# A change to a kernel

A Trainium2 kernel in raw Bass. Each change is traced through the code before it is run; then its result is given, and at the end why.

## The inputs

From the reference program:

~~~python
D_MODEL = 1024
BATCH = 1
SEQ = 256
DEPTH = 2
CHUNK = 64
N_MIXERS = 2
N_SB_LAYERS = (DEPTH + 1) // 2
N_RG_LAYERS = DEPTH // 2
SB_HEADS = 16
SB_HEAD_DIM = D_MODEL // SB_HEADS
Q_BLOCK = 128
RG_WIDTH = D_MODEL
RG_BLOCKS = 16
RG_BLOCK_DIM = RG_WIDTH // RG_BLOCKS
RG_CONV = 4
RG_C = 8.0
D_FF = 4 * D_MODEL
EPS = 1e-6
DEPTH_2 = 1
N_META = 16
CONV_CH = 512
CONV_KERNEL = 31
RWKV_WIDTH = 512
RWKV_HEAD = 64
RWKV_HEADS = RWKV_WIDTH // RWKV_HEAD
RANK_W = 64
RANK_A = 64
RANK_G = 128
N_BRANCH = 2
SHIFT_TOTAL = 3 * RWKV_WIDTH + RANK_W + RANK_A + RANK_G
IN_SPLITS = [CONV_CH, 2 * CONV_CH, 2 * CONV_CH + SHIFT_TOTAL]
IN_TOTAL = 2 * CONV_CH + SHIFT_TOTAL + N_BRANCH * D_MODEL
RWKV_SPLITS = [RWKV_WIDTH, 2 * RWKV_WIDTH, 3 * RWKV_WIDTH, 3 * RWKV_WIDTH + RANK_W, 3 * RWKV_WIDTH + RANK_W + RANK_A]
PEER_HEADS = 8
PEER_NKEYS = 128
PEER_EXPERTS = PEER_NKEYS * PEER_NKEYS
PEER_DHALF = 128
PEER_TOPK = 16
TOK_BLOCK = 256
RMS_EPS = 1e-6
LN_EPS = 1e-5
GN_EPS = 64e-5
def setup_inputs(seed=0):
    out = dict(first_inputs(seed))
    for name, value in second_inputs(seed + 1).items():
        if name != "x":
            out[name + "_2"] = value
    return out
def setup_inputs(seed=0):
    import zlib
    import numpy as np
    out = dict(_drawn_inputs(seed))
    spreads = {}
    factors = {'rg_conv_b': 2.675,
     'rg_b_a': 53.542,
     'rg_b_x': 25.585,
     'g_mix_2': 3.629,
     'conv_b_2': 28.884,
     'conv_ln_g_2': 40.568,
     'conv_ln_b_2': 43.136,
     'w_up_2': 6.665,
     'k_k_2': 18.789,
     'k_a_2': 3.194,
     'gn_g_2': 49.368,
     'gn_b_2': 47.184,
     'g_ffn_2': 25.792,
     'g_final_2': 31.603}
    for name, (base, spread) in spreads.items():
        noise = np.random.default_rng([zlib.crc32(name.encode()), seed]).standard_normal(out[name].shape)
        drawn = base * np.exp(spread * noise) if base else spread * noise
        out[name] = __import__('jax').numpy.asarray(drawn.astype(out[name].dtype))
    for name, factor in factors.items():
        out[name] = (out[name] * factor).astype(out[name].dtype)
    return out
~~~

## The kernel

This version passes the check below. Parts that the changes do not touch are left out, as marked.

~~~python
import math
import concourse.bass as bass
from concourse import mybir
from contextlib import ExitStack
F32 = mybir.dt.float32
U32 = mybir.dt.uint32
ALU = mybir.AluOpType
ACT = mybir.ActivationFunctionType
AX = mybir.AxisListType
P = 128
D = 1024
KT = D // P
SEQ = 256
META = 16
TOK = META + SEQ
FF = 4 * D
HEADS = 16
HD = 64
CONV = 4
CK = 31
RW = 512
RT = RW // P
RH = RW // HD
CH = 64
NCH = 5
WT = NCH * CH
PADC = CH - META
ZT = 14
PH = 8
NK = 128
TOPK = 16
SEL = PH * TOPK
EPS, LN_EPS, GN_EPS = 1e-6, 1e-5, 64e-5
DECAY = -math.exp(-0.5)
LEVELS = 6
RING = 4
SLOT = 2048
BANKS = 8
GR = 16
NEG = -3.0e38
N_ROW_DMAS = 27
class Plan:
    def __init__(self):
        self.n, self.at, self.uses = 0, {}, [0] * BANKS
    def add(self, name, bank=None):
        b = self.n % BANKS if bank is None else bank
        self.n += 1
        self.at[name] = (self.n, b, self.uses[b])
        self.uses[b] += 1
    def loop(self, name, rounds, banks, more=0):
        self.at[name] = (self.n, list(banks), [self.uses[b] for b in banks])
        self.n += rounds * (len(banks) + more)
        for b in banks:
            self.uses[b] += rounds
def make_plan():
    plan = Plan()
    for kt in range(KT):
# ... lines 58 to 74 left out
    for layer in range(2):
# ... lines 76 to 82 left out
                plan.add(f"rgo{m}")
        plan.add(f"ms{1 + 2 * layer}")
        plan.loop(f"up{layer}", 4, range(BANKS))
        plan.loop(f"down{layer}", 4, (0, 1), more=3)
    plan.add("ms4")
    plan.add("ms5")
    for m in range(ZT):
# ... lines 90 to 159 left out
SLOTS = {}
# ... lines 161 to 164 left out
    SLOTS[_name] = _at
    _at += _count
N_SLOTS = _at
RS_AT = {0: 1, 1: 2, 2: 3, 3: 4, 4: 5, 5: 6, "gn": 7, "ln": 8, 6: 9}
H_AT = {0: 0, 1: 1, 2: 2, 3: 3, 5: 4, 6: 5}
def make_release(plan):
    rel = {}
    def of(phase, *last_groups):
        for j, name in enumerate(last_groups):
            rel[SLOTS[phase] + j] = plan.at[name][0]
    of("qkv", "q1", "q3", "q5", "q7", "k1", "k3", "k5", "k7", "v0_1", "v1_1", "v2_1", "v3_1")
    of("wo", *[f"wo{m}" for m in (1, 3, 5, 7)])
    of("rg_in", *[f"rg{m}" for m in range(1, 2 * KT, 2)])
# ... lines 178 to 184 left out
    of("keys", "key3")
    of("w_q", *[f"pq{m}" for m in range(1, 2 * PH, 2)])
    for layer in range(2):
        for s in range(16):
            i, j = divmod(s, 4)
            rel[SLOTS[f"up{layer}"] + s] = plan.at[f"up{layer}"][0] + 8 * i + 2 * (j + 1)
            rel[SLOTS[f"down{layer}"] + s] = plan.at[f"down{layer}"][0] + 5 * i + (j + 1 if j < 3 else 5)
    return rel
def build(nc, x, norm_mix, norm_mlp, mlp_w1, mlp_w2, sb_w_qkv, sb_w_o, rg_w_in, rg_conv_w,
          rg_conv_b, rg_w_a, rg_b_a, rg_w_x, rg_b_x, rg_lambda, rg_w_o, norm_final, meta_tokens,
# ... lines 195 to 198 left out
    with ctx:
        def sb(name, shape, dt=F32):
            return ctx.enter_context(nc.sbuf_tensor(name, shape, dt))
        def sem(name):
            return ctx.enter_context(nc.semaphore(name))
        plan = make_plan()
        release = make_release(plan)
        bank = [ctx.enter_context(nc.psum_tensor(f"bank{b}", [P, 512], F32)) for b in range(BANKS)]
        wring = sb("wring", [P, RING, SLOT])
        xT = sb("xT", [P, KT, TOK])
        hT = sb("hT", [P, KT, TOK])
        sq = sb("sq", [P, KT, TOK])
        rs = sb("rs", [P, WT])
# ... lines 212 to 228 left out
        updown = sb("updown", [P, RW])
        gup = sb("gup", [P, RW])
        lamc = sb("lamc", [P, 5, KT])
        omka = sb("omka", [P, RT])
        pend = sb("pend", [P, RT, NCH])
        ARENA = 30000
        arena = sb("arena", [P, ARENA])
        def area(at, *shape):
            size = math.prod(shape)
            assert at + size <= ARENA, (at, shape)
            flat = arena[:, at:at + size]
            if len(shape) == 1:
                return flat
            if len(shape) == 2:
                return flat.rearrange("p (a b) -> p a b", b=shape[1])
            return flat.rearrange("p (a b c) -> p a b c", b=shape[1], c=shape[2])
# ... lines 245 to 247 left out
        qT, kT, V, oT = area(4096, KT, SEQ), area(6144, KT, SEQ), area(8192, 2, D), area(10240, KT, SEQ)
        lnz, sp, wexp = area(12288, 2, 384), area(13056, 2, 384), area(13824, 2, 384)
        mtmp = area(15000, P)
        uT, utmp = area(0, FF // P, SEQ), area(FF // P * SEQ, 2, SEQ)
        gate = area(8192, KT, SEQ)
        xraw = area(10240, KT, SEQ + CONV - 1)
        xc = area(12312, KT, SEQ)
        rS, iS, aS, tS, mS = (area(14360 + 2048 * j, KT, SEQ) for j in range(5))
        bd = area(24600, 2, KT, P)
        U = area(0, RT, CK - 1 + TOK)
# ... lines 258 to 269 left out
        GAB = area(10296, 2 * KT, SEQ)
# ... lines 271 to 295 left out
        def grow(j):
            if j < 8:
                return wring[:, j // 2, (j % 2) * D:(j % 2 + 1) * D]
            return g_arena[:, j - 8, :]
        consts_built, pool_chain, act_chain, dve_chain = map(sem, (
            "consts_built", "pool_chain", "act_chain", "dve_chain"))
        x_loaded, rows_loaded, bd_loaded, updown_loaded, gfin_loaded = map(sem, (
            "x_loaded", "rows_loaded", "bd_loaded", "updown_loaded", "gfin_loaded"))
        w_loaded = [sem(f"w_loaded{j}") for j in range(RING)]
        group_done = sem("group_done")
        bank_free = [sem(f"bank_free{b}") for b in range(BANKS)]
        x_ready, sq_ready, mean_ready, rs_ready, h_ready = map(sem, (
            "x_ready", "sq_ready", "mean_ready", "rs_ready", "h_ready"))
        lnz_ready, sp_ready, cum_done, w_ready, o_done, u_ready = map(sem, (
            "lnz_ready", "sp_ready", "cum_done", "w_ready", "o_done", "u_ready"))
        lam_ready, xc_ready, ri_ready, at_ready, m_ready, mroot_ready, y_ready = map(sem, (
            "lam_ready", "xc_ready", "ri_ready", "at_ready", "m_ready", "mroot_ready", "y_ready"))
        zf_ready, kks_ready, lw_ready, kkn_ready, ksq_ready, lp_ready, p_ready, rk_ready, kb_ready = map(sem, (
# ... lines 314 to 326 left out
        def norm_cols(j):
            return slice(0, TOK) if j == 5 else slice(META, TOK)
        real = slice(META, TOK)
        block = ctx.enter_context(nc.Block())
        def wait_group(eng, name):
            n, b, _ = plan.at[name]
            eng.wait_ge(group_done, n)
            return bank[b]
        def free(name):
            return bank_free[plan.at[name][1]]
        def wait_out(eng, *names):
            for name in names:
                _, b, used = plan.at[name]
                eng.wait_ge(bank_free[b], used + 1)
        @block.sync
        def _(sp_):
            def load(s, src, kt, cols):
                if s >= RING:
                    sp_.wait_ge(group_done, release[s - RING])
                dst = wring[:, s % RING, 0:kt * cols].rearrange("p (k n) -> p k n", n=cols)
                sp_.dma_start(dst, src).then_inc(w_loaded[s % RING], 16)
            def load_columns(name, w, c0, count):
                for j in range(count):
                    load(SLOTS[name] + j,
                         w.rearrange("(k p) n -> p k n", p=P)[:, :, c0 + 256 * j:c0 + 256 * (j + 1)], KT, 256)
            def loop_up(layer):
                s0, n0 = SLOTS[f"up{layer}"], plan.at[f"up{layer}"][0]
                w = mlp_w1[layer].rearrange("(k p) (r n) -> p k r n", p=P, n=256)
                with sp_.Fori(0, 4, 1) as i:
                    for j in range(4):
                        sp_.wait_ge(group_done, i * 8 + (n0 - 8 + 2 * (j + 1)))
                        sp_.dma_start(wring[:, (s0 + j) % RING, :].rearrange("p (k n) -> p k n", n=256),
                                      w[:, :, i * 4 + j, :]).then_inc(w_loaded[(s0 + j) % RING], 16)
            def loop_down(layer):
                s0, n0 = SLOTS[f"down{layer}"], plan.at[f"down{layer}"][0]
                w = mlp_w2[layer].rearrange("(q k p) (r n) -> q p k r n", p=P, k=KT, n=256)
                with sp_.Fori(0, 4, 1) as i:
                    for j in range(4):
                        sp_.wait_ge(group_done, i * 5 + (n0 - 5 + (j + 1 if j < 3 else 5)))
                        sp_.dma_start(wring[:, (s0 + j) % RING, :].rearrange("p (k n) -> p k n", n=256),
                                      w[j][:, :, i, :]).then_inc(w_loaded[(s0 + j) % RING], 16)
            load_columns("qkv", sb_w_qkv[0], 0, 12)
            load_columns("wo", sb_w_o[0], 0, 4)
            loop_up(0)
            loop_down(0)
            for j in range(8):
                c0 = (D if j < 4 else 0) + 256 * (j % 4)
                load(SLOTS["rg_in"] + j, rg_w_in[0].rearrange("(k p) n -> p k n", p=P)[:, :, c0:c0 + 256], KT, 256)
            load_columns("rg_o", rg_w_o[0], 0, 4)
            loop_up(1)
            loop_down(1)
            load_columns("w_rwkv", w_in[0], 1024, 7)
            load_columns("w_conv", w_in[0], 0, 4)
            load_columns("w_gate", w_in[0], 1024 + 1792, 8)
            for name, w in (("rwkv_out", w_rwkv_out), ("conv_out", w_conv_out)):
                for j in range(2):
                    load(SLOTS[name] + j,
                         w[0].rearrange("(k p) n -> p k n", p=P)[:, :, 512 * j:512 * (j + 1)], RT, 512)
            load_columns("wo2", w_o2[0], 0, 4)
            load(SLOTS["keys"], sub_keys[0].rearrange("h c n d -> n (h c) d"), 2 * PH, NK)
            load_columns("w_q", w_q[0], 0, 8)
            for tt in range(2):
                sp_.wait_ge(fin_ready, tt + 1)
                sp_.dma_start(out[0, tt * P:(tt + 1) * P, :], yacc).then_inc(out_written, 16)
            sp_.wait_ge(out_written, 32)
        @block.gpsimd
        def _(pool):
            chain = [0]
            def link(ins):
                chain[0] += 1
                ins.then_inc(pool_chain, 1)
                pool.wait_ge(pool_chain, chain[0])
            g = nc.gpsimd
            def keep(t, pattern, base, mult, fill=0.0):
                link(g.affine_select(out=t, in_=t, compare_op=ALU.is_ge, fill=fill, base=base,
                                     pattern=pattern, channel_multiplier=mult))
# ... lines 403 to 418 left out
            def diagonal(dst, make):
                make()
                link(g.tensor_copy(dst[0:CH], mtmp[0:CH, 0:CH]))
                link(g.tensor_copy(dst[CH:P], mtmp[CH:P, CH:P]))
            def tri(step, base, mult):
                def make():
                    link(g.memset(mtmp, 1.0))
                    keep(mtmp, [[step, P]], base, mult)
                return make
# ... lines 428 to 436 left out
                def block_ts():
                    link(g.memset(mtmp, 1.0))
                    m4 = mtmp.rearrange("p (m h j) -> p m h j", h=2, j=b)
                    keep(m4, [[-2 * b, nb], [-P, 2], [0, b]], -b, 1)
                    keep(m4, [[2 * b, nb], [0, 2], [0, b]], 2 * b - 1, -1)
                def block_st():
                    link(g.memset(mtmp, 1.0))
                    m4 = mtmp.rearrange("p (m h j) -> p m h j", h=2, j=b)
                    keep(m4, [[-2 * b, nb], [P, 2], [0, b]], -P, 1)
                    keep(m4, [[2 * b, nb], [0, 2], [0, b]], b - 1, -1)
# ... lines 447 to 450 left out
            g.iota(io16[:], [[1, TOPK]], base=0, channel_multiplier=0,
                   allow_small_or_imprecise_dtypes=True).then_inc(io_ready, 1)
            pool.sem_inc(consts_built, 1)
            link(g.memset(bd, 0.0))
            for s_, w in ((0, rg_w_a), (1, rg_w_x)):
                wv = w[0].rearrange("(k two) i j -> two i k j", two=2)
                for half in range(2):
                    pool.dma_start(bd[half * HD:(half + 1) * HD, s_, :, half * HD:(half + 1) * HD],
                                   wv[half]).then_inc(bd_loaded, 16)
            pool.dma_start(updown[0:64, :], w_up[0]).then_inc(updown_loaded, 16)
            pool.dma_start(updown[64:128, :], a_up[0]).then_inc(updown_loaded, 16)
            pool.dma_start(gup[:], g_up[0]).then_inc(updown_loaded, 16)
            for tt in range(2):
                for which, table in ((0, expert_u), (1, expert_v)):
                    first = (2 * tt + which) * (SEL // GR)
                    if which == 0:
                        pool.wait_ge(eidx_ready, tt + 1)
                    with pool.Fori(0, SEL // GR // 2, 1) as i:
                        for half in range(2):
                            r16 = i * (2 * GR) + (first + half) * GR
                            pool.wait_ge(rows_free, r16 + 1)
                            pool.sem_inc(slot_seen, 1)
                            g.tensor_copy(eix[half][:], eidx[:, tt, bass.ds(i * (2 * GR) + half * GR, GR)]
# ... lines 474 to 483 left out
        def _(act):
            chain = [0]
            a = nc.scalar
            def link(ins):
                chain[0] += 1
                ins.then_inc(act_chain, 1)
                act.wait_ge(act_chain, chain[0])
            act.dma_start(xnat, x[0].rearrange("(t p) n -> p t n", p=P)).then_inc(x_loaded, 16)
            act.dma_start(metanat[0:META, :], meta_tokens).then_inc(x_loaded, 16)
            def row(t, at, v, r):
                act.dma_start(rows[at:at + r, t, :], v.rearrange("(r p) -> r p", p=P)).then_inc(rows_loaded, 16)
# ... lines 495 to 503 left out
                                     r_k[0].rearrange("h n -> (h n)"), gn_g[0], gn_b[0])):
                row(2, v * RT, src, RT)
            row(2, 10 * RT, mu_shift[0], ZT)
            def norm(j):
                c = norm_cols(j)
                for kt in range(KT):
                    act.wait_ge(x_ready, KT * j + kt + 1)
                    a.activation(sq[:, kt, c], xT[:, kt, c], ACT.Square).then_inc(sq_ready, 1)
                act.wait_ge(mean_ready, j + 1)
                n = c.stop - c.start
                a.activation(rs[:, 0:n], rtmp[:, 0:n], ACT.Sqrt).then_inc(rs_ready, 1)
            norm(0)
            for m in range(KT):
                pb = wait_group(act, f"q{m}")
                a.activation(qT[:, m, :], pb[:, 0:SEQ], ACT.Copy, scale=HD ** -0.5).then_inc(free(f"q{m}"), 1)
            a.preload_act_table_set("natural_log_exp_and_others")
            for i in range(HEADS + 1):
# ... lines 521 to 528 left out
                if i >= 1:
                    h = i - 1
                    act.wait_ge(cum_done, h + 1)
                    if h >= 2:
                        if h % 2:
                            wait_group(act, f"o{(h - 2) // 2}")
                        else:
                            act.wait_ge(o_done, h // 2)
                    a.activation(wexp[:, h % 2, :], bank[plan.at[f"z{h}"][1]][:, 0:384],
                                 ACT.Exp).then_inc(free(f"z{h}"), 1)
            norm(1)
            wait_out(act, "par")
            lam = par[:, 12 * KT:13 * KT]
            link(a.activation(lamc[:, 0, :], lam, ACT.Abs))
# ... lines 543 to 562 left out
                a.activation(tS[:, m, :], rS[:, m, :], ACT.Tanh, scale=lamc[:, 3, m:m + 1]).then_inc(at_ready, 1)
            act.wait_ge(m_ready, 1)
            a.activation(mS, mS, ACT.Sqrt).then_inc(mroot_ready, 1)
            norm(3)
            norm(4)
            norm(5)
            act.wait_ge(zf_ready, 1)
            for m in range(ZT):
                pb = wait_group(act, f"zr{m}")
                a.activation(zr[:, m, 1:], pb[:, 0:TOK], ACT.Copy).then_inc(free(f"zr{m}"), 1)
            for m in range(RT):
                pb = wait_group(act, f"val{m}")
# ... lines 575 to 653 left out
        def _(dve):
            chain = [0]
            v = nc.vector
            def link(ins):
                chain[0] += 1
                ins.then_inc(dve_chain, 1)
                dve.wait_ge(dve_chain, chain[0])
            def mark(ins):
                chain[0] += 1
                ins.then_inc(dve_chain, 1)
            def settle():
                dve.wait_ge(dve_chain, chain[0])
            def pc(i, m):
                return par[:, i * KT + m:i * KT + m + 1]
            def pr(i, m):
                return par[:, 256 + RT * i + m:257 + RT * i + m]
            def norm(j, gain, dst=hT):
                c = norm_cols(j)
                n = c.stop - c.start
                pb = wait_group(dve, f"ms{j}")
                link(v.tensor_scalar(rtmp[:, 0:n], pb[:, 0:n], EPS, None, ALU.add))
                link(v.reciprocal(rtmp[:, 0:n], rtmp[:, 0:n]))
                dve.sem_inc(free(f"ms{j}"), 1)
                dve.sem_inc(mean_ready, 1)
                dve.wait_ge(rs_ready, RS_AT[j])
                for kt in range(KT):
                    ins = v.scalar_tensor_tensor(dst[:, kt, c], xT[:, kt, c], pc(gain, kt), rs[:, 0:n],
                                                 ALU.mult, ALU.mult)
                    ins.then_inc(h_ready if dst is hT else x_ready, 1)
            def residual(names):
                for kt, name in enumerate(names):
                    pb = wait_group(dve, name)
                    link(v.tensor_tensor(xT[:, kt, real], xT[:, kt, real], pb[:, 0:SEQ], ALU.add))
                    dve.sem_inc(free(name), 1)
                    dve.sem_inc(x_ready, 1)
            for kt in range(KT):
                pb = wait_group(dve, f"xT{kt}")
                link(v.tensor_copy(xT[:, kt, :], pb[:, 0:TOK]))
                dve.sem_inc(free(f"xT{kt}"), 1)
# ... lines 693 to 708 left out
            for i in range(HEADS + 3):
# ... lines 710 to 716 left out
                if 1 <= i <= HEADS:
                    h = i - 1
                    wait_out(dve, f"z{h}")
                    v.scalar_tensor_tensor(wexp[:, h % 2, :], wexp[:, h % 2, :], 2.0, attn_mask[:],
                                           ALU.min, ALU.mult).then_inc(w_ready, 1)
                if i >= 3 and i % 2 == 1:
                    q = (i - 3) // 2
                    pb = wait_group(dve, f"o{q}")
                    v.tensor_copy(oT[:, q, :], pb[:, 0:SEQ]).then_inc(free(f"o{q}"), 1)
            residual([f"wo{m}" for m in range(KT)])
            def mlp(layer):
                n0, banks, used = plan.at[f"up{layer}"]
                with dve.Fori(0, 4, 1) as i:
                    for j in range(BANKS):
                        dve.wait_ge(group_done, i * BANKS + (n0 + j + 1))
                        t = utmp[:, j % 2, :]
                        v.tensor_scalar(t, bank[banks[j]][:, 0:SEQ], 0.0, None,
                                        ALU.max).then_inc(bank_free[banks[j]], 1)
                        dve.wait_ge(bank_free[banks[j]], i + (used[j] + 1))
                        v.tensor_tensor(uT[:, i * BANKS + j, :], t, t, ALU.mult).then_inc(u_ready, 1)
                n0, banks, used = plan.at[f"down{layer}"]
                with dve.Fori(0, 4, 1) as i:
                    for j in range(2):
                        dve.wait_ge(group_done, i * 5 + (n0 + 3 + j + 1))
                        xs = xT[:, i * 2 + j, real]
                        v.tensor_tensor(xs, xs, bank[banks[j]][:, 0:SEQ], ALU.add).then_inc(x_ready, 1)
                        dve.wait_ge(x_ready, i * 2 + (KT * (2 + 2 * layer) + j + 1))
                        dve.sem_inc(bank_free[banks[j]], 1)
            norm(1, 2)
            mlp(0)
            dve.wait_ge(lam_ready, 1)
            link(v.tensor_scalar(lamc[:, 3, :], par[:, 12 * KT:13 * KT], -1.0, 0.0, ALU.mult, ALU.max))
# ... lines 749 to 773 left out
            settle()
            wait_out(dve, *[f"rg{KT + m}" for m in range(KT)])
            v.tensor_tensor(gate, gate, rS, ALU.mult).then_inc(y_ready, 1)
            residual([f"rgo{m}" for m in range(KT)])
            norm(3, 3)
            mlp(1)
            norm(4, 4, xT)
            v.memset(zf[:, :, 0:PADC], 0.0).then_inc(dve_chain, 1)
# ... lines 782 to 844 left out
            def chunks(t):
                return t.rearrange("p m (c j) -> p (m c) j", j=CH)
# ... lines 847 to 864 left out
            def block_of(dst, src, which, tt):
                n = CH if tt == 0 else P
                return v.tensor_tensor(dst[0:n, tt], src[0:n, tt],
                                       lvl[0:n, which, :].unsqueeze(1).broadcast_to([n, RH, CH]), ALU.mult)
# ... lines 869 to 1039 left out
            def share(tt):
                g3 = gsel[:, tt, :].rearrange("p (h s) -> p h s", s=TOPK)
                dve.wait_ge(gsel_exp, 4 * (tt + 1))
                link(v.tensor_reduce(psm, g3, AX.X, ALU.add))
                link(v.reciprocal(psm, psm))
                link(v.tensor_tensor(g3, g3, psm.unsqueeze(2).broadcast_to([P, PH, TOPK]), ALU.mult))
# ... lines 1046 to 1050 left out
            def dot_rounds(tt, r0, count):
                first = 2 * tt * (SEL // GR) + r0
                with dve.Fori(0, count, 1) as i:
                    for j in range(GR):
                        dve.wait_ge(row_loaded[j], i * 16 + 16 * (first + 1))
                        v.tensor_tensor_reduce(out=junk, in0=grow(j), in1=fnat[:, tt, :], scale=1.0, scalar=0.0,
                                               op0=ALU.mult, op1=ALU.add,
                                               accum_out=dot16[:, j:j + 1]).then_inc(rows_free, 1)
                        dve.wait_ge(rows_free, i * GR + (GR * (first + 1) + j + 1))
                    v.tensor_copy(dots[:, tt, bass.ds(i * GR + r0 * GR, GR)], dot16).then_inc(dot_saved, 1)
                    dve.wait_ge(dot_saved, i + (SEL // GR * tt + r0 + 1))
# ... lines 1062 to 1096 left out
        def _(pe):
            mm = nc.tensor.matmul
            def open_bank(name):
                _, b, used = plan.at[name]
                if used:
                    pe.wait_ge(bank_free[b], used)
                return bank[b]
            def transposed(dst, src, n):
                return nc.tensor.transpose(dst, src, ident[0:n, 0:n])
# ... lines 1106 to 1120 left out
            def norm(j):
                c = norm_cols(j)
                pb = open_bank(f"ms{j}")
                for kt in range(KT):
                    pe.wait_ge(sq_ready, KT * j + kt + 1)
                    last = mm(pb[:, 0:c.stop - c.start], mean_d[:], sq[:, kt, c], start=kt == 0, stop=kt == KT - 1)
                last.then_inc(group_done, 1)
            def slot(s, cols=256):
                pe.wait_ge(w_loaded[s % RING], 16 * (s // RING + 1))
                return wring[:, s % RING, :].rearrange("p (k n) -> p k n", n=cols)
            def project(names, s0, moving, kts, cols=256, ready=None):
                per = cols // P
                for g_, name in enumerate(names):
                    if g_ % per == 0:
                        w = slot(s0 + g_ // per, cols)
                    pb = open_bank(name)
                    for kt in range(kts):
                        if g_ == 0 and ready is not None:
                            pe.wait_ge(*ready(kt))
                        r = moving(kt)
                        last = mm(pb[:, 0:r.shape[-1]], w[:, kt, (g_ % per) * P:(g_ % per + 1) * P], r,
                                  start=kt == 0, stop=kt == kts - 1)
                    last.then_inc(group_done, 1)
            def h_real(kt):
                return hT[:, kt, real]
            def h_all(kt):
                return hT[:, kt, :]
            def h_wait(j):
                return lambda kt: (h_ready, KT * H_AT[j] + kt + 1)
# ... lines 1150 to 1162 left out
            for i in range(HEADS + 2):
# ... lines 1164 to 1177 left out
                if i >= 2:
# ... lines 1179 to 1186 left out
                    last = mm(o_[:, P:256], V[:, 1, h * HD:(h + 1) * HD], wexp[:, h % 2, 256:384],
                              start=False, stop=True)
                    last.then_inc(group_done if h % 2 else o_done, 1)
            wait_out(pe, *[f"o{q}" for q in range(KT)])
            project([f"wo{m}" for m in range(KT)], SLOTS["wo"], lambda kt: oT[:, kt, :], KT)
            def mlp(layer):
                norm(1 + 2 * layer)
                pe.wait_ge(h_ready, KT * (H_AT[1 + 2 * layer] + 1))
                n0, banks, used = plan.at[f"up{layer}"]
                s0 = SLOTS[f"up{layer}"]
                with pe.Fori(0, 4, 1) as i:
                    for j in range(BANKS):
                        s = s0 + j // 2
                        if j % 2 == 0:
                            pe.wait_ge(w_loaded[s % RING], i * 16 + 16 * (s // RING + 1))
                        w = wring[:, s % RING, :].rearrange("p (k n) -> p k n", n=256)
                        pe.wait_ge(bank_free[banks[j]], i + used[j])
                        for kt in range(KT):
                            last = mm(bank[banks[j]][:, 0:SEQ], w[:, kt, (j % 2) * P:(j % 2 + 1) * P], h_real(kt),
                                      start=kt == 0, stop=kt == KT - 1)
                        last.then_inc(group_done, 1)
                n0, banks, used = plan.at[f"down{layer}"]
                s0 = SLOTS[f"down{layer}"]
                pe.wait_ge(u_ready, 32 * (layer + 1))
                with pe.Fori(0, 4, 1) as i:
                    for j in range(2):
                        pe.wait_ge(bank_free[banks[j]], i + used[j])
                    for q in range(4):
                        s = s0 + q
                        pe.wait_ge(w_loaded[s % RING], i * 16 + 16 * (s // RING + 1))
                        w = wring[:, s % RING, :].rearrange("p (k n) -> p k n", n=256)
                        for j in range(2):
                            for kt in range(KT):
                                last = mm(bank[banks[j]][:, 0:SEQ], w[:, kt, j * P:(j + 1) * P],
                                          uT[:, q * KT + kt, :], start=(q == 0 and kt == 0),
                                          stop=(q == 3 and kt == KT - 1))
                            if q == 3 or j == 1:
                                last.then_inc(group_done, 1)
            mlp(0)
            norm(2)
            project([f"rg{m}" for m in range(2 * KT)], SLOTS["rg_in"], h_real, KT, ready=h_wait(2))
            pe.wait_ge(bd_loaded, 64)
            for m in range(KT):
# ... lines 1230 to 1240 left out
            def one(name, lhsT, rhs):
                pb = open_bank(name)
                mm(pb[:, 0:rhs.shape[-1]], lhsT, rhs, start=True, stop=True).then_inc(group_done, 1)
# ... lines 1244 to 1266 left out
            def head(t, h, c):
                return t[HD * (h % 2):HD * (h % 2 + 1), h // 2, CH * c:CH * (c + 1)]
            def chunks_of(tt):
                return [0] if tt == 0 else [2 * tt - 1, 2 * tt]
# ... lines 1271 to 1280 left out
            def per_chunk(name, left, right, tt):
                pb = open_bank(name)
                for half in range(len(chunks_of(tt))):
                    r_ = slice(CH * half, CH * (half + 1))
                    for h in range(RH):
                        last = mm(pb[r_, CH * h:CH * (h + 1)], left[r_, tt, h, :], right[r_, tt, h, :],
                                  start=True, stop=True)
                last.then_inc(group_done, 1)
# ... lines 1289 to 1370 left out
            def scores(tt, m):
                pb = open_bank(f"sc{tt}_{m}")
                wait_out(pe, *[f"pq{j}" for j in range(4 * m, 4 * m + 4)])
                for j in range(4):
                    last = mm(pb[:, j * P:(j + 1) * P], pq[:, 4 * m + j, tt * P:(tt + 1) * P],
                              keyT[:, 4 * m + j, :], start=True, stop=True)
                last.then_inc(group_done, 1)
# ... lines 1378 to 1393 left out
_INS = ['x', 'norm_mix', 'norm_mlp', 'mlp_w1', 'mlp_w2', 'sb_w_qkv', 'sb_w_o', 'rg_w_in', 'rg_conv_w',
# ... lines 1395 to 1399 left out
def kernel(**inputs):
# ... lines 1401 to 1406 left out
    for name in _INS:
        a = _np.ascontiguousarray(inputs[name])
        arrays[f"in_{name}_dram"] = a
        args.append(nc.dram_tensor(f"in_{name}_dram", a.shape, _mybir.dt.from_np(a.dtype), kind="ExternalInput").ap())
    shape = (1, SEQ, D)
    args.append(nc.dram_tensor("out_0_dram", shape, _mybir.dt.float32, kind="ExternalOutput").ap())
# ... lines 1413 to 1416 left out
~~~

## The check

Each version is built for the chip and then run in the instruction-level simulator with its race detector on. The run must end, and the outputs must be finite and agree with the reference within bounds. A version can fail by a data race, a semaphore race, a deadlock, NaN or inf, wrong values, a read of memory that it has not written, or a refusal by the build. The simulator fills memory that was never written with NaN and refuses most reads of bytes that still belong to an earlier tile.

## Change 1, to the kernel above

~~~diff
--- before.py
+++ after.py
@@ -3,6 +3,7 @@
 from concourse import mybir
 from contextlib import ExitStack
 F32 = mybir.dt.float32
+F32R = mybir.dt.float32r
 U32 = mybir.dt.uint32
 ALU = mybir.AluOpType
 ACT = mybir.ActivationFunctionType
@@ -37,6 +38,8 @@
 SLOT = 2048
 BANKS = 8
 GR = 16
+UNITS = 4
+MLP_UNITS = 2 * 2 * FF // 256
 NEG = -3.0e38
 N_ROW_DMAS = 27
 class Plan:
@@ -83,7 +86,7 @@
                 plan.add(f"rgo{m}")
         plan.add(f"ms{1 + 2 * layer}")
         plan.loop(f"up{layer}", 4, range(BANKS))
-        plan.loop(f"down{layer}", 4, (0, 1), more=3)
+        plan.loop(f"down{layer}", 4, (0, 1), more=6)
     plan.add("ms4")
     plan.add("ms5")
     for m in range(ZT):
@@ -171,7 +174,7 @@
     rel = {}
     def of(phase, *last_groups):
         for j, name in enumerate(last_groups):
-            rel[SLOTS[phase] + j] = plan.at[name][0]
+            rel[SLOTS[phase] + j] = (False, plan.at[name][0])
     of("qkv", "q1", "q3", "q5", "q7", "k1", "k3", "k5", "k7", "v0_1", "v1_1", "v2_1", "v3_1")
     of("wo", *[f"wo{m}" for m in (1, 3, 5, 7)])
     of("rg_in", *[f"rg{m}" for m in range(1, 2 * KT, 2)])
@@ -185,10 +188,8 @@
     of("keys", "key3")
     of("w_q", *[f"pq{m}" for m in range(1, 2 * PH, 2)])
     for layer in range(2):
-        for s in range(16):
-            i, j = divmod(s, 4)
-            rel[SLOTS[f"up{layer}"] + s] = plan.at[f"up{layer}"][0] + 8 * i + 2 * (j + 1)
-            rel[SLOTS[f"down{layer}"] + s] = plan.at[f"down{layer}"][0] + 5 * i + (j + 1 if j < 3 else 5)
+        for s in range(MLP_UNITS // 2):
+            rel[SLOTS[f"up{layer}"] + s] = (True, layer * MLP_UNITS + 2 * (s + 1))
     return rel
 def build(nc, x, norm_mix, norm_mlp, mlp_w1, mlp_w2, sb_w_qkv, sb_w_o, rg_w_in, rg_conv_w,
           rg_conv_b, rg_w_a, rg_b_a, rg_w_x, rg_b_x, rg_lambda, rg_w_o, norm_final, meta_tokens,
@@ -231,6 +232,14 @@
         lamc = sb("lamc", [P, 5, KT])
         omka = sb("omka", [P, RT])
         pend = sb("pend", [P, RT, NCH])
+        with ExitStack() as overlay:
+            def split(name, *shape):
+                return [overlay.enter_context(nc.sbuf_tensor(f"{name}_{part}", [P, *shape], F32R))
+                        for part in ("high", "low")]
+            u_hl = split("u", FF // P, SEQ)
+            x_hl = split("x", KT, SEQ)
+            w_hl = split("w", UNITS, KT, P)
+        SPLIT_END = 2 * SEQ * (FF // P + KT) + 2 * UNITS * KT * P
         ARENA = 30000
         arena = sb("arena", [P, ARENA])
         def area(at, *shape):
@@ -248,7 +257,7 @@
         qT, kT, V, oT = area(4096, KT, SEQ), area(6144, KT, SEQ), area(8192, 2, D), area(10240, KT, SEQ)
         lnz, sp, wexp = area(12288, 2, 384), area(13056, 2, 384), area(13824, 2, 384)
         mtmp = area(15000, P)
-        uT, utmp = area(0, FF // P, SEQ), area(FF // P * SEQ, 2, SEQ)
+        utmp = area(SPLIT_END, 4, SEQ)
         gate = area(8192, KT, SEQ)
         xraw = area(10240, KT, SEQ + CONV - 1)
         xc = area(12312, KT, SEQ)
@@ -306,8 +315,9 @@
         bank_free = [sem(f"bank_free{b}") for b in range(BANKS)]
         x_ready, sq_ready, mean_ready, rs_ready, h_ready = map(sem, (
             "x_ready", "sq_ready", "mean_ready", "rs_ready", "h_ready"))
-        lnz_ready, sp_ready, cum_done, w_ready, o_done, u_ready = map(sem, (
-            "lnz_ready", "sp_ready", "cum_done", "w_ready", "o_done", "u_ready"))
+        lnz_ready, sp_ready, cum_done, w_ready, o_done, u_step = map(sem, (
+            "lnz_ready", "sp_ready", "cum_done", "w_ready", "o_done", "u_step"))
+        xg_ready, x_high, w_high, w_split = map(sem, ("xg_ready", "x_high", "w_high", "w_split"))
         lam_ready, xc_ready, ri_ready, at_ready, m_ready, mroot_ready, y_ready = map(sem, (
             "lam_ready", "xc_ready", "ri_ready", "at_ready", "m_ready", "mroot_ready", "y_ready"))
         zf_ready, kks_ready, lw_ready, kkn_ready, ksq_ready, lp_ready, p_ready, rk_ready, kb_ready = map(sem, (
@@ -338,43 +348,46 @@
             for name in names:
                 _, b, used = plan.at[name]
                 eng.wait_ge(bank_free[b], used + 1)
+        def raw_unit(j):
+            w = wring[:, (j // 2) % RING, :].rearrange("p (k n) -> p k n", n=256)
+            return w[:, :, (j % 2) * P:(j % 2 + 1) * P]
         @block.sync
         def _(sp_):
             def load(s, src, kt, cols):
                 if s >= RING:
-                    sp_.wait_ge(group_done, release[s - RING])
+                    is_split, n = release[s - RING]
+                    sp_.wait_ge(w_split if is_split else group_done, n)
                 dst = wring[:, s % RING, 0:kt * cols].rearrange("p (k n) -> p k n", n=cols)
                 sp_.dma_start(dst, src).then_inc(w_loaded[s % RING], 16)
             def load_columns(name, w, c0, count):
                 for j in range(count):
                     load(SLOTS[name] + j,
                          w.rearrange("(k p) n -> p k n", p=P)[:, :, c0 + 256 * j:c0 + 256 * (j + 1)], KT, 256)
-            def loop_up(layer):
-                s0, n0 = SLOTS[f"up{layer}"], plan.at[f"up{layer}"][0]
-                w = mlp_w1[layer].rearrange("(k p) (r n) -> p k r n", p=P, n=256)
+            def load_mlp(layer):
+                s0, n0 = SLOTS[f"up{layer}"], layer * MLP_UNITS
+                up = mlp_w1[layer].rearrange("(k p) (r n) -> p k r n", p=P, n=256)
+                down = mlp_w2[layer].rearrange("(q k p) (r n) -> q p k r n", p=P, k=KT, n=256)
+                for j in range(RING):
+                    load(s0 + j, up[:, :, j, :], KT, 256)
+                with sp_.Fori(0, 3, 1) as i:
+                    for j in range(RING):
+                        sp_.wait_ge(w_split, i * (2 * RING) + (n0 + 2 * (j + 1)))
+                        sp_.dma_start(wring[:, (s0 + j) % RING, :].rearrange("p (k n) -> p k n", n=256),
+                                      up[:, :, bass.ds(i * RING + (RING + j), 1), :].rearrange("p k r n -> p k (r n)")
+                                      ).then_inc(w_loaded[(s0 + j) % RING], 16)
                 with sp_.Fori(0, 4, 1) as i:
-                    for j in range(4):
-                        sp_.wait_ge(group_done, i * 8 + (n0 - 8 + 2 * (j + 1)))
+                    for j in range(RING):
+                        sp_.wait_ge(w_split, i * (2 * RING) + (n0 + 3 * 2 * RING + 2 * (j + 1)))
                         sp_.dma_start(wring[:, (s0 + j) % RING, :].rearrange("p (k n) -> p k n", n=256),
-                                      w[:, :, i * 4 + j, :]).then_inc(w_loaded[(s0 + j) % RING], 16)
-            def loop_down(layer):
-                s0, n0 = SLOTS[f"down{layer}"], plan.at[f"down{layer}"][0]
-                w = mlp_w2[layer].rearrange("(q k p) (r n) -> q p k r n", p=P, k=KT, n=256)
-                with sp_.Fori(0, 4, 1) as i:
-                    for j in range(4):
-                        sp_.wait_ge(group_done, i * 5 + (n0 - 5 + (j + 1 if j < 3 else 5)))
-                        sp_.dma_start(wring[:, (s0 + j) % RING, :].rearrange("p (k n) -> p k n", n=256),
-                                      w[j][:, :, i, :]).then_inc(w_loaded[(s0 + j) % RING], 16)
+                                      down[j][:, :, i, :]).then_inc(w_loaded[(s0 + j) % RING], 16)
             load_columns("qkv", sb_w_qkv[0], 0, 12)
             load_columns("wo", sb_w_o[0], 0, 4)
-            loop_up(0)
-            loop_down(0)
+            load_mlp(0)
             for j in range(8):
                 c0 = (D if j < 4 else 0) + 256 * (j % 4)
                 load(SLOTS["rg_in"] + j, rg_w_in[0].rearrange("(k p) n -> p k n", p=P)[:, :, c0:c0 + 256], KT, 256)
             load_columns("rg_o", rg_w_o[0], 0, 4)
-            loop_up(1)
-            loop_down(1)
+            load_mlp(1)
             load_columns("w_rwkv", w_in[0], 1024, 7)
             load_columns("w_conv", w_in[0], 0, 4)
             load_columns("w_gate", w_in[0], 1024 + 1792, 8)
@@ -451,15 +464,25 @@
             g.iota(io16[:], [[1, TOPK]], base=0, channel_multiplier=0,
                    allow_small_or_imprecise_dtypes=True).then_inc(io_ready, 1)
             pool.sem_inc(consts_built, 1)
+            pool.dma_start(updown[0:64, :], w_up[0]).then_inc(updown_loaded, 16)
+            pool.dma_start(updown[64:128, :], a_up[0]).then_inc(updown_loaded, 16)
+            pool.dma_start(gup[:], g_up[0]).then_inc(updown_loaded, 16)
+            def split_low(layer):
+                n0 = layer * MLP_UNITS
+                with pool.Fori(0, MLP_UNITS // 8, 1) as i:
+                    for j in range(8):
+                        pool.wait_ge(w_high, i * 8 + (n0 + j + 1))
+                        g.tensor_tensor(w_hl[1][:, j % UNITS], raw_unit(j), w_hl[0][:, j % UNITS].bitcast(F32),
+                                        ALU.subtract).then_inc(w_split, 1)
+            split_low(0)
+            pool.wait_ge(group_done, plan.at["ms2"][0])
             link(g.memset(bd, 0.0))
             for s_, w in ((0, rg_w_a), (1, rg_w_x)):
                 wv = w[0].rearrange("(k two) i j -> two i k j", two=2)
                 for half in range(2):
                     pool.dma_start(bd[half * HD:(half + 1) * HD, s_, :, half * HD:(half + 1) * HD],
                                    wv[half]).then_inc(bd_loaded, 16)
-            pool.dma_start(updown[0:64, :], w_up[0]).then_inc(updown_loaded, 16)
-            pool.dma_start(updown[64:128, :], a_up[0]).then_inc(updown_loaded, 16)
-            pool.dma_start(gup[:], g_up[0]).then_inc(updown_loaded, 16)
+            split_low(1)
             for tt in range(2):
                 for which, table in ((0, expert_u), (1, expert_v)):
                     first = (2 * tt + which) * (SEL // GR)
@@ -504,14 +527,29 @@
                                      r_k[0].rearrange("h n -> (h n)"), gn_g[0], gn_b[0])):
                 row(2, v * RT, src, RT)
             row(2, 10 * RT, mu_shift[0], ZT)
-            def norm(j):
+            def norm(j, split_at=None):
                 c = norm_cols(j)
                 for kt in range(KT):
                     act.wait_ge(x_ready, KT * j + kt + 1)
                     a.activation(sq[:, kt, c], xT[:, kt, c], ACT.Square).then_inc(sq_ready, 1)
+                    if split_at is not None:
+                        act.wait_ge(xg_ready, split_at + kt + 1)
+                        a.activation(x_hl[0][:, kt, :], hT[:, kt, real], ACT.Copy).then_inc(x_high, 1)
                 act.wait_ge(mean_ready, j + 1)
                 n = c.stop - c.start
                 a.activation(rs[:, 0:n], rtmp[:, 0:n], ACT.Sqrt).then_inc(rs_ready, 1)
+            def split_high(layer, i, j):
+                s = SLOTS[f"up{layer}"] + j // 2
+                if j % 2 == 0:
+                    act.wait_ge(w_loaded[s % RING], i * 16 + 16 * (s // RING + 1))
+                act.wait_ge(group_done, i * 8 + (plan.at[f"up{layer}"][0] + j - UNITS + 1))
+                a.activation(w_hl[0][:, j % UNITS], raw_unit(j), ACT.Copy).then_inc(w_high, 1)
+            def split_weights(layer):
+                with act.Fori(0, MLP_UNITS // 8 - 1, 1) as i:
+                    for j in range(UNITS, UNITS + 8):
+                        split_high(layer, i, j)
+                for j in range(UNITS):
+                    split_high(layer, 0, MLP_UNITS - UNITS + j)
             norm(0)
             for m in range(KT):
                 pb = wait_group(act, f"q{m}")
@@ -536,7 +574,10 @@
                             act.wait_ge(o_done, h // 2)
                     a.activation(wexp[:, h % 2, :], bank[plan.at[f"z{h}"][1]][:, 0:384],
                                  ACT.Exp).then_inc(free(f"z{h}"), 1)
-            norm(1)
+            for j in range(UNITS):
+                split_high(0, 0, j)
+            norm(1, split_at=0)
+            split_weights(0)
             wait_out(act, "par")
             lam = par[:, 12 * KT:13 * KT]
             link(a.activation(lamc[:, 0, :], lam, ACT.Abs))
@@ -563,7 +604,11 @@
                 a.activation(tS[:, m, :], rS[:, m, :], ACT.Tanh, scale=lamc[:, 3, m:m + 1]).then_inc(at_ready, 1)
             act.wait_ge(m_ready, 1)
             a.activation(mS, mS, ACT.Sqrt).then_inc(mroot_ready, 1)
-            norm(3)
+            act.wait_ge(y_ready, 1)
+            for j in range(UNITS):
+                split_high(1, 0, j)
+            norm(3, split_at=KT)
+            split_weights(1)
             norm(4)
             norm(5)
             act.wait_ge(zf_ready, 1)
@@ -676,16 +721,25 @@
                 dve.sem_inc(free(f"ms{j}"), 1)
                 dve.sem_inc(mean_ready, 1)
                 dve.wait_ge(rs_ready, RS_AT[j])
+                if gain is None:
+                    return
                 for kt in range(KT):
                     ins = v.scalar_tensor_tensor(dst[:, kt, c], xT[:, kt, c], pc(gain, kt), rs[:, 0:n],
                                                  ALU.mult, ALU.mult)
                     ins.then_inc(h_ready if dst is hT else x_ready, 1)
-            def residual(names):
+            def residual(names, gain=None):
                 for kt, name in enumerate(names):
                     pb = wait_group(dve, name)
                     link(v.tensor_tensor(xT[:, kt, real], xT[:, kt, real], pb[:, 0:SEQ], ALU.add))
                     dve.sem_inc(free(name), 1)
                     dve.sem_inc(x_ready, 1)
+                    if gain is not None:
+                        v.tensor_scalar(hT[:, kt, real], xT[:, kt, real], pc(gain, kt), None,
+                                        ALU.mult).then_inc(xg_ready, 1)
+                for kt in range(KT if gain is not None else 0):
+                    dve.wait_ge(x_high, KT * (gain - 2) + kt + 1)
+                    v.tensor_tensor(x_hl[1][:, kt, :], hT[:, kt, real], x_hl[0][:, kt, :].bitcast(F32),
+                                    ALU.subtract).then_inc(h_ready, 1)
             for kt in range(KT):
                 pb = wait_group(dve, f"xT{kt}")
                 link(v.tensor_copy(xT[:, kt, :], pb[:, 0:TOK]))
@@ -723,26 +777,34 @@
                     q = (i - 3) // 2
                     pb = wait_group(dve, f"o{q}")
                     v.tensor_copy(oT[:, q, :], pb[:, 0:SEQ]).then_inc(free(f"o{q}"), 1)
-            residual([f"wo{m}" for m in range(KT)])
+            residual([f"wo{m}" for m in range(KT)], gain=2)
             def mlp(layer):
                 n0, banks, used = plan.at[f"up{layer}"]
                 with dve.Fori(0, 4, 1) as i:
                     for j in range(BANKS):
                         dve.wait_ge(group_done, i * BANKS + (n0 + j + 1))
-                        t = utmp[:, j % 2, :]
-                        v.tensor_scalar(t, bank[banks[j]][:, 0:SEQ], 0.0, None,
-                                        ALU.max).then_inc(bank_free[banks[j]], 1)
+                        def step(k):
+                            dve.wait_ge(u_step, i * (3 * BANKS) + (3 * (FF // P * layer + j) + k))
+                        t, u_ = utmp[:, j % 2, :], utmp[:, 2 + j % 2, :]
+                        high, low = (u_hl[part][:, bass.ds(i * BANKS + j, 1), :].rearrange("p a b -> p (a b)")
+                                     for part in range(2))
+                        v.scalar_tensor_tensor(t, bank[banks[j]][:, 0:SEQ], 0.0, rs[:, 0:SEQ], ALU.max,
+                                               ALU.mult).then_inc(bank_free[banks[j]], 1)
                         dve.wait_ge(bank_free[banks[j]], i + (used[j] + 1))
-                        v.tensor_tensor(uT[:, i * BANKS + j, :], t, t, ALU.mult).then_inc(u_ready, 1)
+                        v.tensor_tensor(u_, t, t, ALU.mult).then_inc(u_step, 1)
+                        step(1)
+                        v.tensor_copy(high, u_).then_inc(u_step, 1)
+                        step(2)
+                        v.tensor_tensor(low, u_, high.bitcast(F32), ALU.subtract).then_inc(u_step, 1)
                 n0, banks, used = plan.at[f"down{layer}"]
                 with dve.Fori(0, 4, 1) as i:
                     for j in range(2):
-                        dve.wait_ge(group_done, i * 5 + (n0 + 3 + j + 1))
+                        dve.wait_ge(group_done, i * 8 + (n0 + 6 + j + 1))
                         xs = xT[:, i * 2 + j, real]
                         v.tensor_tensor(xs, xs, bank[banks[j]][:, 0:SEQ], ALU.add).then_inc(x_ready, 1)
                         dve.wait_ge(x_ready, i * 2 + (KT * (2 + 2 * layer) + j + 1))
                         dve.sem_inc(bank_free[banks[j]], 1)
-            norm(1, 2)
+            norm(1, None)
             mlp(0)
             dve.wait_ge(lam_ready, 1)
             link(v.tensor_scalar(lamc[:, 3, :], par[:, 12 * KT:13 * KT], -1.0, 0.0, ALU.mult, ALU.max))
@@ -774,8 +836,8 @@
             settle()
             wait_out(dve, *[f"rg{KT + m}" for m in range(KT)])
             v.tensor_tensor(gate, gate, rS, ALU.mult).then_inc(y_ready, 1)
-            residual([f"rgo{m}" for m in range(KT)])
-            norm(3, 3)
+            residual([f"rgo{m}" for m in range(KT)], gain=3)
+            norm(3, None)
             mlp(1)
             norm(4, 4, xT)
             v.memset(zf[:, :, 0:PADC], 0.0).then_inc(dve_chain, 1)
@@ -1192,36 +1254,33 @@
             def mlp(layer):
                 norm(1 + 2 * layer)
                 pe.wait_ge(h_ready, KT * (H_AT[1 + 2 * layer] + 1))
+                split0 = layer * MLP_UNITS
+                def products(bank_, unit, moving, kt, start, stop):
+                    high, low = (w[:, unit % UNITS, kt, :] for w in w_hl)
+                    mm(bank_, high, moving[0][:, kt, :], start=start, stop=False)
+                    mm(bank_, high, moving[1][:, kt, :], start=False, stop=False)
+                    return mm(bank_, low, moving[0][:, kt, :], start=False, stop=stop)
                 n0, banks, used = plan.at[f"up{layer}"]
-                s0 = SLOTS[f"up{layer}"]
                 with pe.Fori(0, 4, 1) as i:
                     for j in range(BANKS):
-                        s = s0 + j // 2
-                        if j % 2 == 0:
-                            pe.wait_ge(w_loaded[s % RING], i * 16 + 16 * (s // RING + 1))
-                        w = wring[:, s % RING, :].rearrange("p (k n) -> p k n", n=256)
+                        pe.wait_ge(w_split, i * 8 + (split0 + j + 1))
                         pe.wait_ge(bank_free[banks[j]], i + used[j])
                         for kt in range(KT):
-                            last = mm(bank[banks[j]][:, 0:SEQ], w[:, kt, (j % 2) * P:(j % 2 + 1) * P], h_real(kt),
-                                      start=kt == 0, stop=kt == KT - 1)
+                            last = products(bank[banks[j]][:, 0:SEQ], j, x_hl, kt, kt == 0, kt == KT - 1)
                         last.then_inc(group_done, 1)
                 n0, banks, used = plan.at[f"down{layer}"]
-                s0 = SLOTS[f"down{layer}"]
-                pe.wait_ge(u_ready, 32 * (layer + 1))
+                pe.wait_ge(u_step, 3 * FF // P * (layer + 1))
                 with pe.Fori(0, 4, 1) as i:
                     for j in range(2):
                         pe.wait_ge(bank_free[banks[j]], i + used[j])
                     for q in range(4):
-                        s = s0 + q
-                        pe.wait_ge(w_loaded[s % RING], i * 16 + 16 * (s // RING + 1))
-                        w = wring[:, s % RING, :].rearrange("p (k n) -> p k n", n=256)
                         for j in range(2):
+                            pe.wait_ge(w_split, i * 8 + (split0 + MLP_UNITS // 2 + 2 * q + j + 1))
+                            u_q = [u_[:, q * KT:(q + 1) * KT, :] for u_ in u_hl]
                             for kt in range(KT):
-                                last = mm(bank[banks[j]][:, 0:SEQ], w[:, kt, j * P:(j + 1) * P],
-                                          uT[:, q * KT + kt, :], start=(q == 0 and kt == 0),
-                                          stop=(q == 3 and kt == KT - 1))
-                            if q == 3 or j == 1:
-                                last.then_inc(group_done, 1)
+                                last = products(bank[banks[j]][:, 0:SEQ], 2 * q + j, u_q, kt,
+                                                q == 0 and kt == 0, q == 3 and kt == KT - 1)
+                            last.then_inc(group_done, 1)
             mlp(0)
             norm(2)
             project([f"rg{m}" for m in range(2 * KT)], SLOTS["rg_in"], h_real, KT, ready=h_wait(2))
~~~

### Trace

1. The hunks, in order.
 - Constants: F32R, UNITS = 4, MLP_UNITS = 2·2·4096/256 = 64.
 - Plan: `more=6` for down, so 8 groups a round.
 - Release: pairs (is_split, n); MLP slots released by `w_split`.
 - Buffers: u_hl, x_hl, w_hl in an ExitStack closed before `arena` is allocated, so they overlay the arena; utmp moves to SPLIT_END.
 - Semaphores: u_step, xg_ready, x_high, w_high, w_split.
 - SP: load_mlp. Pool: split_low, bd memset moved. ACT: split_high, norm with split_at.
 - DVE: residual with gain, mlp in three steps. PE: three products per kt.

2. Overlay size. u_hl takes 2·32·256 = 16384 floats, x_hl 2·8·256 = 4096, w_hl 2·4·8·128 = 8192. The sum is 28672, equal to SPLIT_END = 2·256·40 + 2·4·8·128 = 20480 + 8192. utmp ends at 28672 + 1024 = 29696, below 30000. Offsets are u high 0–8191, u low 8192–16383, x high 16384–18431, x low 18432–20479, w high 20480–24575, w low 24576–28671. The arena already existed, so no growth.

3. Who lives in the arena before layer 0's splits? qT, kT, V, oT at 4096–12287; lnz, sp, wexp up to 14591; mtmp at 15000–15127. Early w high at 20480 is written by ACT after the attention loop. The printed attention areas end below 16384. xnat, metanat and rows lie on omitted lines; g_arena too. Their last reads are transposes at the start, far before the attention exponentials. x_hl high at 16384 follows the same reasoning. u high 0–8191 covers qT and kT, whose readers end before the up loop; u low covers V, oT (8192–12287) and wexp. DVE's first u write needs up group 1, hence PE past `wo`, whose matmuls read oT, so all PE readers are complete. The PE queue completes matmuls in order, as the Trainium skill's TensorE page states.

4. Weight counts, layer 0. `split_high(0,0,j)` for j = 0..3: if j % 2 == 0, wait w_loaded[s%4] ≥ 16·(s//4+1). SLOTS["up0"] is 12+4 = 16 if the order is qkv, wo, up; 16%4 = 0, and the ring index in raw_unit, `(j // 2) % RING`, needs SLOTS a multiple of 4. up1: 16+32+8+4 = 60, also a multiple of 4 on the printed loads. It then waits on group_done ≥ n0 + j − 3. For j = 0 that is n0 − 3, for j = 3 n0: groups before `up0`, with ms1 the group numbered n0.

5. Is that a deadlock? j = 3 waits group_done ≥ n0, that is ms1 finished. The four calls come before `norm(1, split_at=0)`, which makes the Squares ms1 needs.
 - Plan.add increments n before storing, so ms1's number is n, and loop stores `self.n`, which equals ms1's number. The first up group is n0+1, confirmed by DVE's wait `n0 + j + 1`.
 - So j = 3 needs group_done ≥ n0 + 3 − 4 + 1 = n0, the completion of ms1.
 - PE's norm(1) waits `sq_ready ≥ KT·1 + kt + 1`, incremented only by ACT's Square in norm(1), which stands after the wait in ACT's program order.

6. Recheck of the arithmetic: `plan.at[f"up{layer}"][0] + j - UNITS + 1` = n0 + j − 4 + 1. With j = 0: n0 − 3; 1: n0 − 2; 2: n0 − 1; 3: n0. For j = 4 it is n0 + 1, the first up group, which frees unit slot 0: the formula is correct for steady state. For j = 3 it demands the group with number n0.7. The numbering itself, since the finding rests on it. The printed lines `plan.add(f"ms{1 + 2 * layer}")` and `plan.loop(f"up{layer}", 4, range(BANKS))` are adjacent. `add` stores the count after its increment; `loop` stores it unchanged. PE's `norm(j)` ends with `last.then_inc(group_done, 1)`, one increment per group, and DVE's norm waits `wait_group(dve, "ms1")` for exactly n0. Before ms1 ends, group_done stops at n0 − 1, after wo7. Could another PE group fill the place? PE's `mlp(0)` starts with `norm(1 + 2 * layer)`, directly after the wo projection, and up groups follow behind it. Even heads increment o_done instead of group_done, and the plan's exact waits (`wait_group(act, "q0")` and so on) already match the counts. No other increment exists on the printed lines.

8. Following the state. ACT passes j = 0 (wo5), j = 1 (wo6), j = 2 (wo7), writing w high 0–2, w_high = 3. Pool takes w_split to 3. At j = 3 ACT waits group_done ≥ n0. PE sits at `pe.wait_ge(sq_ready, KT * j + kt + 1)` = 9, while norm(0) left sq_ready at 8. DVE finishes its adds and xg_ready = 8, then waits x_high ≥ 1, which ACT would supply in norm(1). SP waits w_split for the next loads. ACT waits on PE, PE on ACT: a closed cycle, with no schedule around it because each engine runs its stream in order. The removed code had SP waiting at n0 (`n0 - 8 + 2 * 4`), which stalled only a load; here the waiting engine is the producer of ms1's own input.

9. Remaining places, briefly.
 - Down counts: 4 q × 2 j = 8 increments per round, matching `more=6` with two banks, and DVE's waits at n0 + 7 and n0 + 8 of each round.
 - split_low: `range(8)` × 8 trips = 64 units; ACT makes 4 + 7·8 + 4 = 64. The last call uses j = 60..63, with s//RING + 1 over s0 + 30 and 31: consistent.
 - SP: 4 + 12 + 16 = 32 loads a layer, two units each; layer 0's `load` release for rg_in reads up0 entries by slot number. up and down are assumed contiguous there, with MLP_UNITS//2 = 32 slots.
 - u_step: three per tile, 96 per layer, equal to `3 * FF // P`.
 - Moved bd memset waits ms2, after the down matmuls that read w_hl low at 24576; that overlap is ordered.
 - Layer 1 repeats the fault: `split_high(1, 0, 3)` waits for ms3 ahead of norm(3), which feeds it.

10. Other risks before the stop: the float32r operands are written as F32R by ACT, DVE and Pool in SBUF, which Pool may reach; the Trainium skill does not say whether a builder objects to `bitcast` reads, and nothing printed points to a refusal. An early write into w high could meet only arena tenants on omitted lines. The cycle of step 8 is certain on every schedule and comes in layer 0, so a hang is the forecast, in the fourth early weight split on ACT.

Verdict before the run: it deadlocks (chance of passing: 4 in 100).

### Result

The version deadlocked.

~~~text
DeadlockException: Deadlock detected!
simulate(): machine quiescent with 60 timeline(s) still parked — deadlock:
  core 0 I-1933: parked on SemWait { wait: SyncWait { sync_type: semaphore, id: 113, ant_name: Some("group_done"), wait_mode: sem_ge_imm, wait_value: Some(67), wait_reg: None }, receive_overhead_ns: 8 }
  core 0 I-2823: parked on SemWait { wait: SyncWait { sync_type: semaphore, id: 134, ant_name: Some("x_high"), wait_mode: sem_ge_imm, wait_value: Some(1), wait_reg: None }, receive_overhead_ns: 7 }
[cut]
~~~

## Trying a fix

Steps 5 and 8 found this fault. The message's `group_done` wait for 67 is ACT's early split j = 3, whose `n0` counts `ms1`; its `x_high` wait for 1 is DVE's in `residual`. The rest is cut. Layer 1 shares the line; early splits need only the projection before the norm.

~~~diff
--- before.py
+++ after.py
@@ -543,5 +543,5 @@
                 if j % 2 == 0:
                     act.wait_ge(w_loaded[s % RING], i * 16 + 16 * (s // RING + 1))
-                act.wait_ge(group_done, i * 8 + (plan.at[f"up{layer}"][0] + j - UNITS + 1))
+                act.wait_ge(group_done, i * 8 + (plan.at[f"up{layer}"][0] + (j - UNITS + 1 if j >= UNITS else -1)))
                 a.activation(w_hl[0][:, j % UNITS], raw_unit(j), ACT.Copy).then_inc(w_high, 1)
             def split_weights(layer):
~~~

All four early splits now wait for `n0 - 1`, which is `wo7` or `rgo7`. PE reaches either without `norm(1)` or `norm(3)`, so ACT goes on to the Squares. From j = 4 the wait still counts the last reader of the reused unit. No count or buffer changes. The risk lies in what the stop hid: arena tenants on left-out lines under `x_hl` and `u_hl`, the float32r products, and the bounds on values. Chance of passing: 82 in 100.

The patched version passed the check.

The pass confirms that the four early splits no longer wait on their own engine's later work; the patched version was not run on a chip. It cures the fault but orders more than needed: the early splits reuse no slot that their layer's matmuls have read, so the cause's "need only the projection before the norm" asks too much. On the printed lines they need of the projection only the groups that the loads of their own raw weights wait for, in layer 0 `wo1` and `wo3`; `w_loaded` already carries that. Splits 0 and 1 now wait for later groups than in change 1, where they waited for `n0 - 3` and `n0 - 2`; split 2's wait is unchanged. Moving the early calls behind `norm` would also break the cycle. Layer 1's guard was not tested alone.

## Why change 1 failed

The rule comes from the code: what meets a wait must not depend, directly or through other engines, on work that stands behind the wait on the same engine. Within a layer, a slot-reuse wait has a reader to wait for only from the first reuse on, at j = `UNITS`; layer 0's reads of the slots lie before the `y_ready` wait that precedes layer 1's early splits. The kernel before the change put its slot-reuse wait for n0 on SP, which held up a load only. A chip would hang too (not run): the cycle lies in the program's semaphores.

The trace in hindsight. The forecast was right, and steps 5 to 8 decided it. Two side remarks are false. Step 3 counts `g_arena` among the buffers last read by transposes at the start, while the printed `grow(j)` hands it out for j from 8 and `dot_rounds` reads it there. Step 10 says that an early write into w high could meet only tenants on omitted lines, but in layer 1 it covers the end of `aS`, all of `tS` and nearly all of `mS`, which are printed; `act.wait_ge(y_ready, 1)` stands before those splits. The verdict rests on neither. Step 3's view of xnat, metanat and rows, and step 9's slot contiguity, rested on left-out lines. The pass of the patched version, which changes only the count that the early splits wait for, settles in the simulator the doubts over the overlay, the F32R operands with `bitcast`, and the down counts. The second place named, `split_high(1, 0, 3)` ahead of `norm(3, split_at=KT)`, was never reached in the failing run; the same changed line covers it.

To carry over. When a slot-reuse wait is computed as a group number minus the number of slots, evaluate it for the first trips, before any slot has been used, and check that the group it names does not depend on later work of the waiting engine.
